# A change to a kernel

A Trainium2 kernel in Tile. Each change is traced through the code before it is run; then its result is given, and at the end why.

## The inputs

From the reference program:

~~~python
D_MODEL = 1024
BATCH = 1
SEQ = 256
DEPTH = 2
DEC_BATCH = 1
DEC_SEQ = 1024
PAST_LEN = 256
GRID_W = 64
N_HEADS = 8
N_KV = 2
HEAD_DIM = 64
GQA_G = N_HEADS // N_KV
ATT_W = N_HEADS * HEAD_DIM
KV_W = N_KV * HEAD_DIM
WINDOW = 128
BLOCK = 128
ROPE_BASE = 10000.0
LRU_W = 512
LRU_BLOCKS = 8
LRU_BD = LRU_W // LRU_BLOCKS
LRU_CONV = 4
LRU_C = 8.0
FNET_GROUPS = 4
FNET_W = 512
FNET_GD = FNET_W // FNET_GROUPS
HY_W = 512
HY_ORDER = 2
HY_CONV = 3
HY_BANDS = 16
HY_EMB = 1 + 2 * HY_BANDS
HY_HID = 64
HY_FILT = 2 * HY_ORDER * HY_W
HY_DECAY_MIN = math.log(100.0) / 1.5
HY_DECAY_MAX = math.log(100.0) / 0.3
EVEN_IN = ATT_W + 2 * KV_W + 2 * LRU_W
EVEN_OUT = ATT_W + LRU_W
ODD_IN = FNET_W + (HY_ORDER + 1) * HY_W
ODD_OUT = FNET_W + HY_W
D_FF = 4 * D_MODEL
N_MOD = 6
N_EVEN = (DEPTH + 1) // 2
N_ODD = DEPTH // 2
EPS = 1e-6
NEG = -1e30
kernel_name = 'hybrid_diffusion_prefix_step'
~~~

The reference program's inputs, by name, type and shape:

~~~text
x_prompt: float32 [1, 256, 1024]
x_sample: float32 [1, 1024, 1024]
c: float32 [1, 1024]
cache_k: float32 [1, 1, 256, 2, 64]
cache_v: float32 [1, 1, 256, 2, 64]
state_lru: float32 [1, 1, 2, 512]
c_ctx: float32 [1024]
mod_w: float32 [2, 1024, 6144]
mod_b: float32 [2, 6144]
norm_mix: float32 [2, 1024]
norm_mlp: float32 [2, 1024]
norm_final: float32 [1024]
mlp_w1: float32 [2, 1024, 4096]
mlp_w2: float32 [2, 4096, 1024]
ev_w_in: float32 [1, 1024, 1792]
ev_w_out: float32 [1, 1024, 1024]
attn_sink: float32 [1, 8]
lru_conv_w: float32 [1, 4, 512]
lru_conv_b: float32 [1, 512]
lru_w_r: float32 [1, 2, 8, 64, 64]
lru_b_r: float32 [1, 2, 512]
lru_w_i: float32 [1, 2, 8, 64, 64]
lru_b_i: float32 [1, 2, 512]
lru_lambda: float32 [1, 2, 512]
od_w_in: float32 [1, 1024, 2048]
od_w_out: float32 [1, 1024, 1024]
hy_conv_w: float32 [1, 3, 1536]
hy_conv_b: float32 [1, 1536]
hy_w1: float32 [1, 33, 64]
hy_b1: float32 [1, 64]
hy_w2: float32 [1, 64, 64]
hy_b2: float32 [1, 64]
hy_w3: float32 [1, 64, 2048]
hy_freq: float32 [1, 2, 64]
hy_log_decay: float32 [1, 2048]
hy_bias: float32 [1, 2, 512]
~~~

## The kernel

This version passes the check below. Parts that the changes do not touch are left out, as marked.

~~~python
import contextlib
import math
import numpy as np
import concourse.bass as bass
from concourse import mybir
F32 = mybir.dt.float32
F32R = mybir.dt.float32r
AF = mybir.ActivationFunctionType
ALU = mybir.AluOpType
AX = mybir.AxisListType
PSUM = bass.MemoryType.PSUM
DRAM = bass.MemoryType.DRAM
D = 1024
LP = 256
LS = 1024
NT = LP + LS
KD = D // 128
CH = [(0, 256, 0), (256, 512, 1), (768, 512, 1)]
HC = [(0, 258), (258, 512), (770, 512)]
HW = 1282
SLOTS = 24
HSLOTS = 8
EPS = 1e-6
RC = math.sqrt(0.5)
MAGIC = 12582912.0
TWO_PI = 2.0 * math.pi
C1 = 6.28125
C2 = TWO_PI - C1
FWD = {0: 0, 4: 1, 1: 2, 2: 5, 3: 8}
INV = {0: 11, 4: 13, 1: 15, 2: 18, 3: 21}
NBLK = 24
def _hi(a):
    u = np.ascontiguousarray(a, dtype=np.float32).view(np.uint32).astype(np.uint64)
    u = (u + 0x7FF + ((u >> 12) & 1)) & 0xFFFFF000
    return u.astype(np.uint32).view(np.float32)
def _split(a):
    h = _hi(a.astype(np.float32))
    l = _hi((a - h.astype(np.float64)).astype(np.float32))
    return h, l
# ... lines 40 to 42 left out
    def ph(f0):
        return 2 * np.pi * b[:, None] * (f0 + 8 * f[None, :]) / 2048.0
# ... lines 45 to 74 left out
def _const_arrays():
# ... lines 76 to 113 left out
    c["rope"] = np.stack([np.tile(cs, (2, 1)), np.tile(sn, (2, 1))], axis=1).astype(np.float32)
# ... lines 115 to 126 left out
def _pack(i):
    def A(x):
        return np.asarray(x)
# ... lines 130 to 138 left out
    def tiles(w):
        K, M = w.shape
        return w.reshape(K // 128, 128, M // 128, 128).transpose(2, 1, 0, 3).reshape(M // 128, 128, K)
    o["w1"] = np.stack([tiles(w) for w in A(i["mlp_w1"])])
# ... lines 143 to 160 left out
    def cht(v):
        return v.reshape(v.shape[:-1] + (v.shape[-1] // 128, 128))
# ... lines 163 to 192 left out
def f(ap):
    return ap.bitcast(F32)
def build(tc, a, out, dbg=None):
    nc = tc.nc
    V, S, G, T = nc.vector, nc.scalar, nc.gpsimd, nc.tensor
    ld = nc.sync.dma_start
    dbg = dbg or {}
    root = contextlib.ExitStack()
    cp = root.enter_context(tc.tile_pool(name="cp", bufs=1))
    tp = root.enter_context(tc.tile_pool(name="tp", bufs=4))
    wp = root.enter_context(tc.tile_pool(name="wp", bufs=2))
    gp = root.enter_context(tc.tile_pool(name="gp", bufs=SLOTS))
    dp = root.enter_context(tc.tile_pool(name="dp", bufs=1, space=DRAM))
    psum = {}
    def open_banks(pairs=0):
        st = contextlib.ExitStack()
        psum["pairs"] = pairs
        psum["b"] = st.enter_context(tc.tile_pool(name="pb", bufs=pairs or 6, space=PSUM))
        if pairs < 4:
            psum["t"] = st.enter_context(tc.tile_pool(name="pt", bufs=2, space=PSUM))
        psum["st"] = st
    def slot(name, shape, dt=F32, tag="g"):
        return gp.tile(shape, dt, tag=tag, name=name, bufs=SLOTS if tag == "g" else HSLOTS)
    def tmp(name, shape=(128, 512)):
        return tp.tile(list(shape), F32, tag="t", name=name)
    def pbank():
        return psum["b"].tile([128, 2, 512], F32, tag="d", name="pd")
    def bank():
        if psum["pairs"]:
            return pbank()[:, 0]
        return psum["b"].tile([128, 512], F32, tag="b", name="pb")
    def tbank():
        return psum["t"].tile([128, 512], F32, tag="t", name="pt")
    def const(name, shape):
        t = cp.tile(shape, F32, name="c_" + name)
        ld(t, a[name])
        return t
# ... lines 230 to 244 left out
    ones = cp.tile([128, 128], F32, name="ones")
    G.memset(ones, 1.0)
    kscr = dp.tile([2, 5, 2, 128, 1024], F32, name="kscr")
    kscp = dp.tile([2, 2, 2, 128, 512], F32, name="kscp")
    xscr = dp.tile([8, 128, NT], F32, name="xscr")
    bscr = dp.tile([2, 8, 128], F32, name="bscr")
    qscr = dp.tile([4, 128, NT], F32, name="qscr")
    lscr = dp.tile([4, 2, 128, 1283], F32, name="lscr")
    xmid = dp.tile([8, 128, NT], F32, name="xmid")
    uscr = dp.tile([7, 8, 128, 2, NT // 2], F32, name="uscr")
    yscr = dp.tile([8, 128, NT], F32, name="yscr")
    fscr = dp.tile([128, 10, 512], F32, name="fscr")
    x1scr = dp.tile([128, 10, 512], F32, name="x1scr")
    x2scr = dp.tile([4, 128, NT], F32, name="x2scr")
    def sub(eng, o, x, y):
        eng.tensor_tensor(o, x, y, ALU.subtract)
    def split(src, hi, lo, eng=None):
        S.copy(hi, src)
        sub(eng or V, lo, src, f(hi))
    def mm3(ps, seq):
        n = len(seq) * 3
        i = 0
        for (wh, wl), (mh, ml) in seq:
            for w, m in ((wh, mh), (wh, ml), (wl, mh)):
                T.matmul(ps, w, m, start=(i == 0), stop=(i == n - 1))
                i += 1
    WQ = 2
    GBP = (1, 1, 2, 1, 1)
    LDM = ld
    YM = 5
    st = cp.tile([128, 8, 32], F32, name="silu")
    mod = [[cp.tile([128, 8, 2], F32, name=f"mod{l}{i}") for i in range(6)] for l in range(2)]
    sg = cp.tile([128, 8, 2], F32, name="sg")
    G.memset(st, 0.0)
    S.activation(sg, cc, AF.Sigmoid)
    V.tensor_tensor(sg, sg, cc, ALU.mult)
    V.tensor_copy(st[:, :, 0:2], sg)
    def modulation_pe(i, bk=tbank, tags=("wr",)):
        mss = []
        for jj in range(2):
            ws = []
            for n in range(4):
                h, kk = divmod(n, 2)
                if len(tags) == 1:
                    w = slot("mw", [128, 4, 256], F32, "h")
                else:
                    w = wp.tile([128, 4, 256], F32, tag=tags[n % len(tags)], name="mw")
                (ld if len(tags) == 1 else LDM)(w.rearrange("p k c -> p (k c)"), a["mw"][4 * i + 2 * jj + h, kk])
                ws.append(w)
                if len(tags) == 1 or n == 3:
                    if n == 3 and len(tags) > 1:
                        yield
                    if len(tags) > 1 or n == 0:
                        ps = bk()
                    for m in (range(n, n + 1) if len(tags) == 1 else (3, 2, 1, 0)):
# ... lines 300 to 311 left out
        p2 = bk()
# ... lines 313 to 316 left out
    def modulation(l, which):
        for i in which:
            for hf in range(2):
                acc = cp.tile([128, 2, 512], F32, tag="macc", name="macc")
# ... lines 321 to 335 left out
                yield
    def drain(g):
        for _ in g:
            pass
    def pull(g, n=1):
        for _ in range(n):
            next(g, None)
    def mkcoef(name, l, sc, gi):
        t = cp.tile([128, 8, 2], F32, name=name)
        V.tensor_scalar(t, mod[l][sc], 1.0, None, ALU.add)
        V.tensor_tensor(t, t, gn[:, gi].unsqueeze(2).to_broadcast([128, 8, 2]), ALU.mult)
        return t
    ntab = [0]
    def load_tab(cls, inv, where):
# ... lines 350 to 352 left out
        for i in range(nb):
            if where in "gh":
                t = slot("tab", [128, 2, 512], F32R, where)
            else:
                tag = ("wr", "wh", "wl")[i if where == "w" else ntab[0] % 3]
                ntab[0] += 1
                t = wp.tile([128, 2, 512], F32R, tag=tag, name="tab")
# ... lines 360 to 362 left out
    def sp2(src, name, eng=None, tag="g"):
        hi, lo = slot(name + "h", [128, 2, 512], F32R, tag), slot(name + "l", [128, 2, 512], F32R, tag)
        split(src, hi, lo, eng)
        return hi, lo
# ... lines 367 to 369 left out
            def tb(blk, c0):
                return tab[blk][:, 0, kt * 256 + c0:kt * 256 + c0 + 128], tab[blk][:, 1, kt * 256 + c0:kt * 256 + c0 + 128]
# ... lines 372 to 381 left out
    def s4(name, tag="g"):
        return slot(name, [128, 2, 512], F32, tag)
    rcol = cp.tile([128, 2, 2, 4], F32, name="rcol")
    hbias = const("hbias", [128, 8])
    def hidden(filler, fa):
        hw2, hv, ntn, hw1 = fsm[:, 0:128], fsm[:, 128:132], fsm[:, 132:152], fsm[0:33, 152:216]
        zt = zts
# ... lines 389 to 424 left out
    def filt_begin(n):
        o = Filt()
        o.n, o.E, o.O, o.acc, o.w, o.s, o.tab = n, {}, {}, [None, None], {}, {}, {}
        o.ed = s4("ed") if n else hld0
        if n:
            ld(o.ed, a["hld"][:, :, n].to_broadcast([128, 2, 512]))
        else:
            S.activation(o.ed, o.ed, AF.Exp)
        r = s4("w3r")
        ld(r, a["hw3"][:, :, n])
        o.w3r = r
        return o
# ... lines 437 to 451 left out
        o.E[q], o.O[q] = e, od
# ... lines 453 to 462 left out
    def filt_sq(o, q):
        L = 0 if q else 1
        for i, src in enumerate((o.E[q], o.O[q])):
            sq = s4("fsq")
            S.activation(sq, src, AF.Square)
            if o.acc[L] is None:
                o.acc[L] = sq
            else:
                (G if i and q % 2 == 0 else V).tensor_tensor(o.acc[L], o.acc[L], sq, ALU.add)
    def filt_stats(o):
# ... lines 473 to 479 left out
        w = tp.tile([128, 4, 8], F32, tag="fv", name="fv", bufs=1)
# ... lines 481 to 497 left out
        ld(bscr[n], br)
    def filt_out(dst, cls, tab, Ar, Ai, nr):
        for ri in range(2):
            kt = slot("kt", [128, nr, 512])
            for m in range(nr):
                ps = bank()
                fwd_mm(ps, cls, tab, Ar, Ai, ri, m)
                S.copy(kt[:, m, :], ps)
            ld(dst[ri], kt.rearrange("p a b -> p (a b)"))
    def filt_pre(o, odd):
        E = V if o.n else G
# ... lines 509 to 528 left out
    def filt_s(o, cls):
        r, i = o.inp[cls] if cls < 5 else ((o.O if cls == 9 else o.E)[0], None)
        o.s[cls] = (sp2(r, "ar", None, "h"), sp2(i, "ai", V if o.n else G, "h") if i is not None else None)
    def filt_k(o, cls, tc_):
        Ar, Ai = o.s.pop(cls)
        if tc_ not in o.tab:
            o.tab = {tc_: load_tab(tc_, False, "w")}
        tab = o.tab[tc_]
        if cls < 5:
            nr = 1 if cls in (0, 4) else 2
            filt_out(kscr[o.n, cls, :, :, 0:512 * nr], cls, tab, Ar, Ai, nr)
        else:
            filt_out(kscp[o.n, tc_ // 4], tc_, tab, Ar, None, 1)
    class Norm:
        pass
    def norm_begin(coef, shift):
        s = Norm()
        s.coef, s.shift, s.acc, s.x, s.h = coef, shift, None, {}, {}
        return s
    def norm_tile(s, k, x, defer=False):
        sq = slot("nsq", [128, NT], F32, "h" if defer else "g")
        S.activation(sq, x, AF.Square)
        if s.acc is None:
            s.acc = sq
        else:
            G.tensor_tensor(s.acc, s.acc, sq, ALU.add)
        s.x[k] = x
        if s.coef is not None and not defer:
            norm_h(s, k)
    def norm_h(s, k):
        x = s.x[k]
        hi, lo = slot(f"hh{k}", [128, HW], F32R), slot(f"hl{k}", [128, HW], F32R)
        for si, (c0, d0, n) in enumerate(((0, 0, 256), (256, 258, 1024))):
            S.activation(hi[:, d0:d0 + n], x[:, c0:c0 + n], AF.Copy, scale=s.coef[:, k, si:si + 1])
            V.scalar_tensor_tensor(lo[:, d0:d0 + n], x[:, c0:c0 + n], s.coef[:, k, si:si + 1], f(hi[:, d0:d0 + n]), ALU.mult, ALU.subtract)
        split(s.shift[:, k, :], hi[:, 256:258], lo[:, 256:258])
        s.h[k] = hi, lo
    def norm_end(s):
# ... lines 567 to 569 left out
        w = tp.tile([128, 3, 10], F32, tag="nv", name="nv", bufs=2)
# ... lines 571 to 578 left out
        R = cp.tile([128, NT], F32, tag="R", name="R")
        for c0, N, _ in CH:
# ... lines 581 to 588 left out
    def wload(src, n=1024):
        raw = wp.tile([128, 1024], F32, tag="wr", name="wr")[:, 0:n]
        ld(raw, src)
        hi = wp.tile([128, 1024], F32R, tag="wh", name="wh")[:, 0:n]
        lo = wp.tile([128, 1024], F32R, tag="wl", name="wl")[:, 0:n]
        split(raw, hi, lo)
        return hi, lo
# ... lines 596 to 609 left out
    NC = [(c0, N) for c0, N, _ in CH]
    def bvec(ps):
        b = tp.tile([128, 2], F32, tag="bv", name="bv", bufs=4)
        S.copy(b, ps[0][:, 256:258])
        return b
    def evac(ps, R, dst, bias=True):
        b = bvec(ps)
        for c, (c0, N, s) in enumerate(CH):
            V.tensor_tensor(dst(c0, N), ps[c][:, 0:N], R[:, c0:c0 + N], ALU.mult)
        S.activation(dst(0, 256), dst(0, 256), AF.Identity, bias=b[:, 0:1])
        S.activation(dst(256, 1024), dst(256, 1024), AF.Identity, bias=b[:, 1:2])
    def update(ps, gate, m, xold, xnew):
        for c, (c0, N, s) in enumerate(CH):
            V.scalar_tensor_tensor(xnew[:, c0:c0 + N], ps[c][:, 0:N], gate[:, m, s:s + 1],
                                   xold[:, c0:c0 + N], ALU.mult, ALU.add)
    NH = NT // 2
    HN = [(0, 256), (256, 384)]
    NQ = NH // 2
    def acc_part(s, m, x, c0, c1, sq, last):
        if m == 0:
            S.activation(s.acc[:, c0:c1], x[:, c0:c1], AF.Square)
        else:
            S.activation(sq, x[:, c0:c1], AF.Square)
            (V if last else G).tensor_tensor(s.acc[:, c0:c1], s.acc[:, c0:c1], sq, ALU.add)
    def rms_part(s, c0, c1, dg):
        nb = (c1 - c0) // 128
        ps = tbank()
        for t in range(nb):
            T.matmul(ps[:, t:t + 1], s.acc[:, c0 + 128 * t:c0 + 128 * t + 128], ones[:, 0:1], start=True, stop=True)
        w = tp.tile([128, 3, 10], F32, tag="nv", name="nv", bufs=2)
        v, r, q = [w[:, i, 0:nb] for i in range(3)]
# ... lines 641 to 649 left out
                        r.unsqueeze(2).to_broadcast([128, nb, 128]), ALU.mult)
        for z in range(0, c1 - c0, 384):
            n = min(384, c1 - c0 - z)
            p2 = bank()
            T.matmul(p2[:, 0:n], ones, dg[:, z:z + n], start=True, stop=True)
            S.copy(s.R[:, c0 + z:c0 + z + n], p2[:, 0:n])
    LO, HI = slice(0, NH), slice(NH, NT)
    PIECES = ((0, 256, 0), (256, NH, 1))
    def mlp_begin(s, xt):
        s.B = {n: [None] * 4 for n in ("11", "21", "T2", "T1", "T3", "22", "T4")}
        s.y = []
        def b_op(n, i, src, sh, tag="g"):
            t = slot(f"B{n}{i}", [128, 2, NH], F32R, tag)
            ps = ((0, NH, sh),) if not isinstance(sh, tuple) else tuple((p0, p1, sh[si]) for p0, p1, si in PIECES)
            for p0, p1, b_ in ps:
                if b_ is None:
                    S.copy(t[:, 0, p0:p1], src[:, p0:p1])
                else:
                    S.activation(t[:, 0, p0:p1], src[:, p0:p1], AF.Identity, bias=b_)
            for p0, p1, b_ in ps:
                if b_ is None:
                    r = V.tensor_tensor(t[:, 1, p0:p1], src[:, p0:p1], f(t[:, 0, p0:p1]), ALU.subtract)
                else:
                    r = V.scalar_tensor_tensor(t[:, 1, p0:p1], src[:, p0:p1], b_, f(t[:, 0, p0:p1]), ALU.add, ALU.subtract)
            s.B[n][i] = t
            return r
        s.b_op = b_op
        def pair(k):
            return s.shift[:, k, 0:1], s.shift[:, k, 1:2]
        s.pair = pair
        for k in range(8):
            y = xt[k]
            for c0, c1, si in PIECES:
                V.scalar_tensor_tensor(y[:, c0:c1], y[:, c0:c1], s.coef[:, k, si:si + 1], s.R[:, c0:c1], ALU.mult, ALU.mult)
            if k < 4:
                b_op("11", k, y[:, LO], pair(k), "h")
            yield
    def mlp(l, xt, s, filler, nxt, final=False):
        PRE = 2
        R, B, b_op, pair = s.R, s.B, s.b_op, s.pair
        lo, hi = LO, HI
        sh = tp.tile([128, 4, 4], F32, tag="sd", name="sd", bufs=1)
        t1s, t2s, t3s, t4s = [sh[:, i] for i in range(4)]
        V.tensor_tensor(t1s, s.shift[:, 0:4, 1], s.shift[:, 0:4, 0], ALU.subtract)
        V.tensor_tensor(t2s, s.shift[:, 4:8, 1], t1s, ALU.subtract)
        V.tensor_tensor(t3s, s.shift[:, 4:8, 1], s.shift[:, 0:4, 1], ALU.subtract)
        V.tensor_tensor(t4s, s.shift[:, 4:8, 0], t2s, ALU.subtract)
        def after(ins, n):
            return tc.issue_after(ins[-n].ins) if len(ins) >= n else contextlib.nullcontext()
        nw = [0]
        def wtile(src, eng=None):
            t = wp.tile([128, 2, 512], F32R, tag=("wh", "wl")[nw[0] % 2], name="wt")
            nw[0] += 1
            S.copy(t[:, 0], src)
            sub(eng or V, t[:, 1], src, f(t[:, 0]))
            return t
        def wraw(src):
            r = wp.tile([128, 1024], F32, tag="wr", name="wr")
            ld(r, src)
            return r[:, 0:512], r[:, 512:1024]
        def wset(a11, a12, a21, a22, full):
            if full:
                yield wtile(a11)
            s1 = tmp("s1")
            G.tensor_tensor(s1, a21, a22, ALU.add)
            sub(G, a21, a11, a21)
            sub(G, a11, s1, a11)
            yield wtile(s1)
            yield wtile(a11)
            if full:
                yield wtile(a12)
            yield wtile(a21)
            sub(G, a12, a12, a11)
            yield wtile(a12)
            yield wtile(a22)
        def wprep():
            for j in range(16):
                yield from wset(*wraw(a["w1"][l, 2 * j]), *wraw(a["w1"][l, 2 * j + 1]), j >= PRE)
        def product(n, w, onto=None):
            ps = pbank() if onto is None else onto
            for k in range(4):
                for pi, (wi, hi_) in enumerate(((0, 0), (0, 1), (1, 0))):
                    for c in range(2):
                        T.matmul(ps[:, c, 0:NQ], w[:, wi, 128 * k:128 * k + 128], B[n][k][:, hi_, NQ * c:NQ * c + NQ],
                                 start=(onto is None and k == 0 and pi == 0), stop=(k == 3 and pi == 2), skip_group_check=True)
            return ps
        def q2(ps):
            return ps[:, :, 0:NQ]
        def h1(t):
            return t[:, lo].rearrange("p (a b) -> p a b", a=2)
        def h2(t):
            return t[:, hi].rearrange("p (a b) -> p a b", a=2)
        UN = {n: i for i, n in enumerate(("11", "21", "T1", "T2", "T3", "22", "T4"))}
        def keep(n, j, src):
            ld(uscr[UN[n], j // 2, :, j % 2], src)
        def act2(dst, src):
            S.activation(dst, src, AF.Relu)
            S.activation(dst, dst, AF.Square)
        def first(j, u0, w):
            x = product("11", w)
            S.copy(h1(u0), q2(x))
            return x
        def second(j, u0, w):
            V.tensor_tensor(h1(u0), h1(u0), q2(product("21", w)), ALU.add)
            act2(u0[:, lo], u0[:, lo])
            keep("11", j, u0[:, lo])
        wpre = []
        for j in range(PRE):
            wpre.append([wtile(x) for x in wraw(a["w1"][l, 2 * j])])
        los = []
        for i in range(4):
            los.append(b_op("21", i, xt[i + 4][:, lo], pair(i + 4)))
        u0s = [slot("u0", [128, NT], F32, "h") for _ in range(PRE)]
        xs = []
        for j in range(PRE):
            xs.append(first(j, u0s[j], wpre[j][0]))
            pull(s.rms)
        for j in range(PRE):
            second(j, u0s[j], wpre[j][1])
        for i in range(4):
            if i % 2 == 0:
                t2 = slot("t2", [128, 2, NH], F32, "h")
            p, q, z = xt[i], xt[i + 4], t2[:, i % 2]
            E = G if i == 3 else V
            with after(los, 1):
                E.tensor_tensor(p[:, hi], p[:, hi], R[:, hi], ALU.mult)
                sub(E, p[:, lo], p[:, hi], p[:, lo])
                E.tensor_tensor(q[:, hi], q[:, hi], R[:, hi], ALU.mult)
            sub(V, z, q[:, hi], p[:, lo])
            b_op("T2", i, z, (t2s[:, i:i + 1], s.shift[:, i + 4, 1:2]))
            sub(G, q[:, lo], q[:, lo], z)
        for i in range(4):
            b_op("T1", i, xt[i][:, lo], (t1s[:, i:i + 1], None))
        for i in range(4):
            p, q = xt[i], xt[i + 4]
            sub(G, p[:, hi], q[:, hi], p[:, hi])
            b_op("T3", i, p[:, hi], t3s[:, i:i + 1])
        for i in range(4):
            q = xt[i + 4]
            b_op("22", i, q[:, hi], s.shift[:, i + 4, 1:2])
            b_op("T4", i, q[:, lo], (t4s[:, i:i + 1], None), "h" if i == 3 else "g")
        wg = wprep()
        queue = []
        def nextw():
            while len(queue) < 4:
                w = next(wg, None)
                if w is None:
                    break
                queue.append(w)
            return queue.pop(0)
        for j in range(16):
            u0 = u0s[j] if j < PRE else slot("u0", [128, NT], F32, "h")
            x = xs[j] if j < PRE else first(j, u0, nextw())
            u1 = slot("u1", [128, NT], F32, "gh"[j % 2])
            z = product("T1", nextw())
            S.copy(h2(u1), q2(z))
            product("T2", nextw(), x)
            S.copy(h2(u0), q2(x))
            if j >= PRE:
                second(j, u0, nextw())
            product("T3", nextw(), x)
            V.tensor_tensor(h2(u1), h2(u1), q2(x), ALU.add)
            V.scalar_tensor_tensor(u1[:, hi], u1[:, hi], 0.0, u1[:, hi], ALU.max, ALU.mult)
            keep("22", j, u1[:, hi])
            product("22", nextw(), z)
            V.tensor_tensor(h2(u0), h2(u0), q2(z), ALU.add)
            V.scalar_tensor_tensor(u0[:, hi], u0[:, hi], 0.0, u0[:, hi], ALU.max, ALU.mult)
            sub(V, u0[:, lo], u0[:, hi], u0[:, lo])
            keep("T1", j, u0[:, lo])
            sub(G, u0[:, hi], u1[:, hi], u0[:, hi])
            keep("T3", j, u0[:, hi])
            sub(V, u1[:, hi], u1[:, hi], u0[:, lo])
            keep("T2", j, u1[:, hi])
            product("T4", nextw(), x)
            act2(h1(u1), q2(x))
            keep("21", j, u1[:, lo])
            sub(G, u1[:, lo], u1[:, lo], u1[:, hi])
            keep("T4", j, u1[:, lo])
            pull(filler, 4)
        drain(filler)
        psum["st"].close()
        open_banks(4)
        xt = []
        for m in (0, 1, 2, 3, 4, 5, 6, 7):
            t = slot(f"xm{l}{m}", [128, NT])
            ld(t, xmid[m])
            xt.append(t)
        g = mod[l][5]
        A11, A12, A21, A22 = range(4)
        def block(kk, b, tag="wr"):
            if tag == "wr":
                t = wp.tile([128, 1024], F32, tag="wr", name="wr")
            else:
                t = slot("wq", [128, 1024])
            ld(t, a["w2"][l, kk, b])
            return t
        s2 = [None] * 8
        def weights(n, kk):
            if n == "11":
                return block(kk, A11)
            if n == "21":
                return block(kk, A12)
            if n == "T4":
                return block(kk, A22)
            if n == "T2":
                s2[kk] = slot("s2", [128, 1024])
                p, q, r = block(kk, A21), block(kk, A22), block(kk, A11, "g")
                G.tensor_tensor(s2[kk], p, q, ALU.add)
                sub(V, s2[kk], s2[kk], r)
                return s2[kk]
            if n == "T3":
                p, q = block(kk, A11), block(kk, A21, "g")
                sub(G, q, p, q)
                return q
            if n == "T1":
                p, q = block(kk, A21), block(kk, A22, "g")
                G.tensor_tensor(q, p, q, ALU.add)
                return q
            p = block(kk, A12)
            sub(G, p, p, s2[kk])
            return p
        def addto(m, ps, half):
            x = xt[m]
            if half:
                V.scalar_tensor_tensor(h2(x), q2(ps), g[:, m, 1:2], h2(x), ALU.mult, ALU.add)
                return
            for z, z0, z1, si in ((0, 0, 256, 0), (0, 256, NQ, 1), (1, 0, NQ, 1)):
                o = x[:, NQ * z + z0:NQ * z + z1]
                V.scalar_tensor_tensor(o, ps[:, z, z0:z1], g[:, m, si:si + 1], o, ALU.mult, ALU.add)
        fin = norm_begin(None, None)
        if final:
            fin.acc = slot("nacc", [128, NT])
            fin.R = cp.tile([128, NT], F32, tag="R", name="R")
        def ssq(m, c0, c1, first, eng):
            if first:
                S.activation(fin.acc[:, c0:c1], xt[m][:, c0:c1], AF.Square)
            else:
                sq = slot("nsq", [128, c1 - c0])
                S.activation(sq, xt[m][:, c0:c1], AF.Square)
                eng.tensor_tensor(fin.acc[:, c0:c1], fin.acc[:, c0:c1], sq, ALU.add)
        ps = [None] * 4
        for n in ("11", "T2", "T3", "T4", "21", "T1", "22"):
# ... lines 892 to 894 left out
            for kk in range(8):
# ... lines 896 to 900 left out
                w = [wp.tile([128, 2, 512], F32R, tag="w" + x, name="wt") for x in "hl"]
# ... lines 902 to 935 left out
    def even_in(s, R, filler):
# ... lines 937 to 952 left out
        S.activation(e, e, AF.Exp, scale=-1.0)
# ... lines 954 to 975 left out
        FW = slice(2, 1285)
        def T5(n, tag="g"):
            return slot(n, [128, W2], F32, tag)
        def pc(c0):
            return 2 + c0 if c0 == 0 else 5 + c0
        def pads(t):
            for z0, zn in ((0, 2), (258, 3), (1285, 1)):
                G.memset(t[:, z0:z0 + zn], 0.0)
# ... lines 984 to 1065 left out
        def roped(t):
            for s0 in (0, 512):
                c0 = 256 + s0
                q = t[:, c0:c0 + 512]
                r1, r2 = tmp("r1"), tmp("r2")
                V.stream_shuffle(r1, q, smask)
                G.tensor_tensor(r1, r1, rope[1][:, s0:s0 + 512], ALU.mult)
                V.tensor_tensor(r2, q, rope[0][:, s0:s0 + 512], ALU.mult)
                G.tensor_tensor(q, r1, r2, ALU.add)
        def qkv(i, dst):
            w = wload(a["evi"][8 + i])
            ps = proj(w, 0, 128, hs, HC)
            evac(ps, R, lambda c0, N: dst[:, c0:c0 + N])
        def lru_all():
            for j in range(4):
                xc = T5("xc", "h")
                ld(xc[:, FW], lscr[j, 0])
                def late(j=j):
                    g = T5("g", "h")
                    ld(g[:, FW], lscr[j, 1])
                    return g
                yield
                yield from stage_b(j, xc, late, tbank)
        la = lru_all()
        live = [False]
        def step():
            pull(filler, 3)
            if live[0]:
                pull(la, LSTEP)
# ... lines 1095 to 1128 left out
    LSTEP = 13
    LAG = 4
    OA = True
    QN = 4
    QE = V
    def prep(p, qs, tag="g", eng=None, pieces=1):
        q = slot("q", [128, NT])
        ld(q, qscr[p])
        qs += [slot(f"qs{h}", [128, NT], F32R, tag) for h in range(2)]
        yield
        n = NT // pieces
        for h in range(2):
            own, oth = slice(64 * h, 64 * h + 64), slice(64 - 64 * h, 128 - 64 * h)
            for c in range(0, NT, n):
                S.copy(qs[h][own, c:c + n], q[own, c:c + n])
                sub(eng or V, qs[h][oth, c:c + n], q[own, c:c + n], f(qs[h][own, c:c + n]))
                yield
# ... lines 1146 to 1168 left out
    def attention(vt, at, ps_s, ps_t):
        k2, c2, cvt, mask, sink, nsink, qs = at
        def info(qb):
            t0 = qb * 128
            if qb < 2:
                return t0, 0, 256, False
            return t0, max(256, t0 - 128), min(NT, t0 + 256), True
        def tps():
            return ps_t.tile([128, 512], F32, tag="t", name="tps")
        o = [None] * 4
        def mods():
            for i in (4, 3):
                for _ in modulation_pe(i, tps, ("wr", "wr", "wh", "wl")):
                    for _ in range(YM):
                        yield
        mods = mods()
        class Chain:
            def __init__(self, eng):
                self.eng, self.last = eng, None
            def __getattr__(self, name):
                fn = getattr(self.eng, name)
                def call(*args, **kw):
                    with (contextlib.nullcontext() if self.last is None else tc.issue_after(self.last)):
                        r = fn(*args, **kw)
                    self.last = r.ins
                    return r
                return call
        PE, VE, AC = Chain(T), Chain(V), Chain(S)
        def unit(qb, p, qs):
# ... lines 1198 to 1201 left out
            tn = tp.tile([128, 16], F32, tag="tn", name="tn", bufs=8)
            mx, negm, ls, rl = tn[:, 0:2], tn[:, 4:6], tn[:, 6:10].rearrange("p (h c) -> p h c", h=2), tn[:, 12:14]
            s = ps_s.tile([128, 3, 512], F32, tag="s", name="s").rearrange("p a b -> p (a b)")
            def mm(lhs, rhs, z0, z1, c0, i):
                m = min(z1, (z0 // 512 + 1) * 512)
                PE.matmul(s[:, z0:m], lhs, rhs[:, c0:c0 + m - z0], start=(i == 0), stop=(i == 1))
                if m < z1:
                    mm(lhs, rhs, m, z1, c0 + m - z0, i)
# ... lines 1210 to 1285 left out
    def out_proj(wsrc, ys, l, xload, s, order):
        xt = [slot(f"x{l}{m}", [128, NT]) for m in range(8)]
        s.acc = slot("nacc", [128, NT], F32, "h")
        s.R = cp.tile([128, NT], F32, tag="R", name="R")
        prep = iter(())
        for h in range(2):
            for m in range(8):
                x = xt[m]
                if h == 0:
                    ld(x, xload(m))
                w = wload(wsrc[m])
                ps = proj(w, 0, 128, ys, [(NH * h + c0, N) for c0, N in HN], order=order)
                for c, (c0, N) in enumerate(HN):
                    z = slice(NH * h + c0, NH * h + c0 + N)
                    si = 1 if h + c else 0
                    V.scalar_tensor_tensor(x[:, z], ps[c][:, 0:N], mod[l][2][:, m, si:si + 1], x[:, z], ALU.mult, ALU.add)
                ld(xmid[m, :, NH * h:NH * h + NH], x[:, NH * h:NH * h + NH])
                sq = slot("nsq", [128, 2, NH], F32, "h")
                acc_part(s, m, x, NH * h, NH * h + NH, sq[:, 0], m == 7)
                if h:
                    S.activation(x[:, HI], x[:, HI], AF.Copy, scale=s.coef[:, m, 1:2])
                    if m < 2:
                        pull(s.rms)
                    else:
                        if m == 2:
                            prep = mlp_begin(s, xt)
                        pull(prep)
            S.activation(tp.tile([128, 1], F32, tag="dmy", name="dmy", bufs=1), s.acc[:, NH * h:NH * h + 1], AF.Sqrt)
            s.rms = rms_part(s, NH * h, NH * h + NH, sq[:, 1])
        drain(prep)
        return xt
    def odd_in(s, R, vt, h0, filler):
        hs = s.h
        hys = cp.tile([128, 48], F32, name="hys")
        ld(hys, a["hys"])
        hy2 = cp.tile([128, 8, 2, 4], F32, name="hy2")
# ... lines 1322 to 1340 left out
                def pc(c0):
                    return 1 + c0 if c0 == 0 else 3 + c0
# ... lines 1343 to 1354 left out
                def pc(c0):
                    return c0
# ... lines 1357 to 1377 left out
    def hyena(n, vt, Y):
# ... lines 1379 to 1381 left out
        keep, acc, inp, spec, tabs = {}, {}, {}, {}, {}
# ... lines 1383 to 1400 left out
        def kprod(ps, m, P):
            kr, ki, k3 = kq.pop(0)
            t1, t2 = s4("kp1", "h"), s4("kp2", "h")
            xr, xi = ps
            V.tensor_tensor(t1[:, 0], xr, kr, ALU.mult)
            V.tensor_tensor(t1[:, 1], xi, ki, ALU.mult)
            V.tensor_tensor(t2[:, 0], xr, ki, ALU.mult)
            V.tensor_tensor(t2[:, 1], xi, k3, ALU.mult)
            G.tensor_tensor(t1[:, 0], t1[:, 0], t1[:, 1], ALU.subtract)
            G.tensor_tensor(t2[:, 0], t2[:, 0], t2[:, 1], ALU.add)
            split(t1[:, 0], P[0][:, m], P[1][:, m])
            split(t2[:, 0], P[2][:, m], P[3][:, m])
# ... lines 1413 to 1442 left out
        def B(cls, prompt=False):
# ... lines 1444 to 1447 left out
            if nr == 1:
                p2 = [slot(nm, [128, 2, 512], F32R) for nm in ("pr", "pi")]
                P = [p2[i // 2][:, i % 2].unsqueeze(1) for i in range(4)]
            else:
                P = [slot(nm, [128, 2, 512], F32R) for nm in ("prh", "prl", "pih", "pil")]
# ... lines 1453 to 1488 left out
        def cpy(d):
            return lambda b, ps: S.copy(d[:, b], ps)
        def pm(plus, minus, src):
            def e(b, ps):
                for o, op in ((minus, ALU.subtract), (plus, ALU.add))[::-1 if minus is src else 1]:
                    V.tensor_tensor(o[:, b], src[:, b], ps, op)
            return e
        def C(cls):
            tab = tabs["I", cls]
            P = spec.pop((cls, False))
# ... lines 1499 to 1527 left out
        def F(cls):
            tabs["F", cls] = load_tab(cls, False, "r")
        def I(cls):
            tabs["I", cls] = load_tab(cls, True, "r")
# ... lines 1532 to 1567 left out
    def gate0(Y):
        for q in range(5):
            gx = s4("gx")
            ld(gx, x1scr[:, 2 * q:2 * q + 2, :])
            (V if q % 2 else G).tensor_tensor(Y[q], Y[q], gx, ALU.mult)
    def gate1(Y):
        ys = [(slot(f"hyh{j}", [128, NT], F32R), slot(f"hyl{j}", [128, NT], F32R)) for j in range(4)]
        for q in range(5):
            gx = slot("gx", [128, 4, 256])
            ld(gx, x2scr[:, :, 256 * q:256 * q + 256].rearrange("c p t -> p c t"))
            (V if q % 2 else G).tensor_tensor(gx, Y[q].rearrange("p a (b t) -> p (a b) t", t=256), gx, ALU.mult)
            for ct in range(4):
                split(gx[:, ct, :], ys[ct][0][:, 256 * q:256 * q + 256], ys[ct][1][:, 256 * q:256 * q + 256])
        return ys
# ... lines 1582 to 1601 left out
        def fe_w(i):
            return fe[:, 0, 128 * i:128 * i + 128], fe[:, 1, 128 * i:128 * i + 128]
        def f1(ct):
            cs = slice(128 * ct, 128 * ct + 128)
            def sq(g, tb):
                return [((g[0][:, b, cs], g[1][:, b, cs]), (tb[:, 0, 256 * b:256 * b + 256], tb[:, 1, 256 * b:256 * b + 256])) for b in range(2)]
# ... lines 1608 to 1617 left out
            def ev(o, src, view=lambda z: z):
                S.copy(view(xh[:, o[0]:o[1]]), src)
                sub(V, view(xl[:, o[0]:o[1]]), src, view(f(xh[:, o[0]:o[1]])))
            def v2(z):
                return z.rearrange("p (c f) -> p c f", c=2)
# ... lines 1623 to 1643 left out
            def pm(dst_p, dst_m, uu, vv):
                V.tensor_tensor(dst_p, uu, vv, ALU.add)
                V.tensor_tensor(dst_m, uu, vv, ALU.subtract)
# ... lines 1647 to 1662 left out
    def split_all(src, nm):
        r = []
        for j in range(4):
            h, l = slot(f"{nm}h{j}", [128, NT], F32R), slot(f"{nm}l{j}", [128, NT], F32R)
            split(src[j], h, l, G if j % 2 else V)
            r.append((h, l))
        return r
    def dump(name, ts, cols=None):
        if name in dbg:
            for k, t in enumerate(ts):
                ld(dbg[name][k], t)
    with root:
        open_banks()
        def mods_pe():
            for i in (1, 0, 2):
                yield from modulation_pe(i)
# ... lines 1679 to 1684 left out
        def gen(o):
            for q in range(5):
                if q == 0 and o.n:
                    filt_w(o, 0, ntn)
                filt_m(o, q, hst)
                if q < 4 and o.n:
                    filt_w(o, q + 1, ntn)
                if q:
                    filt_sq(o, q - 1)
                yield
            filt_sq(o, 4)
            yield
        for _ in gen(fa):
# ... lines 1698 to 1703 left out
        def xnorm(n):
            for k in range(nk[0], nk[0] + n):
                x = slot("x0", [128, NT])
                ld(x, a["x"][k])
                norm_tile(n0, k, x)
            nk[0] += n
        def dft(o, fill):
            filt_s(o, 5)
            filt_s(o, 9)
            filt_pre(o, False)
            filt_k(o, 5, 0)
            filt_s(o, 0)
# ... lines 1716 to 1719 left out
            filt_s(o, 2)
            filt_pre(o, True)
            filt_k(o, 4, 4)
            fill(1)
# ... lines 1724 to 1731 left out
        def fa_fill(i):
            if i == 0:
                filt_stats(fa)
                S.activation(fb.ed, fb.ed, AF.Exp)
                fb.w3 = sp2(fb.w3r, "w3")
            pull(gb, GBP[i])
        def fb_fill(i):
            xnorm((1, 2, 2, 2, 1)[i])
            if i == 2:
                filt_stats(fb)
# ... lines 1742 to 1744 left out
        vt, at_ = even_in(n0, norm_end(n0), fill)
        drain(fill)
        psum["st"].close()
        with contextlib.ExitStack() as at:
            attention(vt, at_, *[at.enter_context(tc.tile_pool(name=f"pa{i}", bufs=2, space=PSUM)) for i in range(2)])
        open_banks(3)
        ys = [None] * 8
        for k in (4, 5, 6, 7, 0, 1, 2, 3):
            t = slot("yraw", [128, NT])
# ... lines 1754 to 1758 left out
        n1 = norm_begin(mkcoef("cf1", 0, 4, 2), mod[0][3])
        xt = out_proj(a["evo"], ys, 0, lambda m: a["x"][m], n1, [4, 5, 6, 7, 0, 1, 2, 3])
        dump("xm0", xt)
        n2 = norm_begin(None, None)
        n2.coef, n2.shift = cp.tile([128, 8, 2], F32, name="cf2"), mod[1][0]
        def fill2():
            yield from modulation(0, (5,))
            yield from modulation(1, (1, 0))
            V.tensor_scalar(n2.coef, mod[1][1], 1.0, None, ALU.add)
            V.tensor_tensor(n2.coef, n2.coef, gn[:, 1].unsqueeze(2).to_broadcast([128, 8, 2]), ALU.mult)
        xt = mlp(0, xt, n1, fill2(), n2)
        for m in range(8):
            ld(xscr[m], xt[m])
        dump("xl0", xt)
        vt, Y = [], []
        h0 = hyena(0, vt, Y)
        fill = modulation(1, (2, 4, 3, 5))
        odd_in(n2, norm_end(n2), vt, h0, fill)
        drain(fill)
        fn = fnet()
        pull(h0, 4)
        pull(fn)
        drain(h0)
        pull(fn)
        gate0(Y)
        Y1 = []
        h1 = hyena(1, Y, Y1)
        pull(fn)
        for _ in range(3):
            pull(h1)
            pull(fn)
        drain(fn)
        drain(h1)
        Y = Y1
        ysf = []
        for k in range(4):
            t = slot("yraw", [128, NT])
            ld(t, yscr[k])
            ysf.append((slot(f"fyh{k}", [128, NT], F32R), slot(f"fyl{k}", [128, NT], F32R)))
            split(t, *ysf[k], G if k % 2 else V)
        ysh = gate1(Y)
        dump("yh", [f(t[0]) for t in ysh])
        dump("yf", [f(t[0]) for t in ysf])
        n3 = norm_begin(mkcoef("cf3", 1, 4, 3), mod[1][3])
        psum["st"].close()
        open_banks(3)
        xt = out_proj(a["odo"], ysf + ysh, 1, lambda m: xscr[m], n3, None)
        dump("xm1", xt)
        mlp(1, xt, n3, iter(()), None, True)
        psum["st"].close()
_OUTS = {
    "y": (8, 128, NT),
# ... lines 1811 to 1814 left out
def kernel(**inputs):
    import concourse.bacc as _bacc
    import concourse.tile as _tile
    from concourse.bass_utils import run_bass_kernel_spmd as _run
    arrs = dict(_pack(inputs))
    arrs.update(_const_arrays())
    nc = _bacc.Bacc("TRN2", target_bir_lowering=False, num_devices=1)
    arrays, a, out = {}, {}, {}
    for name, v in arrs.items():
        v = np.ascontiguousarray(v, dtype=np.float32)
        arrays[f"in_{name}_dram"] = v
        a[name] = nc.dram_tensor(f"in_{name}_dram", v.shape, F32, kind="ExternalInput").ap()
    for name, shape in _OUTS.items():
        out[name] = nc.dram_tensor(f"out_{name}_dram", shape, F32, kind="ExternalOutput").ap()
    with _tile.TileContext(nc, schedule_with_timeline_sim=True) as tc:
        build(tc, a, out)
    r = _run(nc, [arrays], core_ids=[0]).results[0]
# ... lines 1832 to 1838 left out
~~~

## The check

Each version is built for the chip and then run in the instruction-level simulator with its race detector on. The run must end, and the outputs must be finite and agree with the reference within bounds. A version can fail by a data race, a semaphore race, a deadlock, NaN or inf, wrong values, a read of memory that it has not written, or a refusal by the build. The simulator fills memory that was never written with NaN and refuses most reads of bytes that still belong to an earlier tile. Tile gives a tile its slot at its first write; tiles of one tag take their slots in the order in which the code first writes them, while other ready work may be reordered; a deadlock over slots is found when the kernel is built.

## Change 1, to the kernel above

~~~diff
--- before.py
+++ after.py
@@ -222,6 +222,8 @@
             return pbank()[:, 0]
         return psum["b"].tile([128, 512], F32, tag="b", name="pb")
     def tbank():
+        if psum["pairs"] == 4:
+            return pbank()[:, 0]
         return psum["t"].tile([128, 512], F32, tag="t", name="pt")
     def const(name, shape):
         t = cp.tile(shape, F32, name="c_" + name)
@@ -251,6 +253,7 @@
     qscr = dp.tile([4, 128, NT], F32, name="qscr")
     lscr = dp.tile([4, 2, 128, 1283], F32, name="lscr")
     xmid = dp.tile([8, 128, NT], F32, name="xmid")
+    pscr = dp.tile([4, 128, NT // 2], F32, name="pscr")
     uscr = dp.tile([7, 8, 128, 2, NT // 2], F32, name="uscr")
     yscr = dp.tile([8, 128, NT], F32, name="yscr")
     fscr = dp.tile([128, 10, 512], F32, name="fscr")
@@ -650,7 +653,7 @@
                         r.unsqueeze(2).to_broadcast([128, nb, 128]), ALU.mult)
         for z in range(0, c1 - c0, 384):
             n = min(384, c1 - c0 - z)
-            p2 = bank()
+            p2 = tbank()
             T.matmul(p2[:, 0:n], ones, dg[:, z:z + n], start=True, stop=True)
             S.copy(s.R[:, c0 + z:c0 + z + n], p2[:, 0:n])
     LO, HI = slice(0, NH), slice(NH, NT)
@@ -685,7 +688,7 @@
                 b_op("11", k, y[:, LO], pair(k), "h")
             yield
     def mlp(l, xt, s, filler, nxt, final=False):
-        PRE = 2
+        PRE = 4
         R, B, b_op, pair = s.R, s.B, s.b_op, s.pair
         lo, hi = LO, HI
         sh = tp.tile([128, 4, 4], F32, tag="sd", name="sd", bufs=1)
@@ -694,8 +697,6 @@
         V.tensor_tensor(t2s, s.shift[:, 4:8, 1], t1s, ALU.subtract)
         V.tensor_tensor(t3s, s.shift[:, 4:8, 1], s.shift[:, 0:4, 1], ALU.subtract)
         V.tensor_tensor(t4s, s.shift[:, 4:8, 0], t2s, ALU.subtract)
-        def after(ins, n):
-            return tc.issue_after(ins[-n].ins) if len(ins) >= n else contextlib.nullcontext()
         nw = [0]
         def wtile(src, eng=None):
             t = wp.tile([128, 2, 512], F32R, tag=("wh", "wl")[nw[0] % 2], name="wt")
@@ -703,10 +704,24 @@
             S.copy(t[:, 0], src)
             sub(eng or V, t[:, 1], src, f(t[:, 0]))
             return t
-        def wraw(src):
-            r = wp.tile([128, 1024], F32, tag="wr", name="wr")
+        def wraw(src, tag="wr"):
+            r = wp.tile([128, 1024], F32, tag="wr", name="wr") if tag == "wr" else slot("wg", [128, 1024])
             ld(r, src)
             return r[:, 0:512], r[:, 512:1024]
+        def wpair(ab):
+            for q in range(5):
+                for a11, a12, a21, a22 in ab:
+                    if q == 0:
+                        s1 = tmp("s1")
+                        G.tensor_tensor(s1, a21, a22, ALU.add)
+                        sub(G, a21, a11, a21)
+                        sub(G, a11, s1, a11)
+                        yield wtile(s1)
+                    elif q == 3:
+                        sub(G, a12, a12, a11)
+                        yield wtile(a12)
+                    else:
+                        yield wtile((a11, a11, a21, None, a22)[q])
         def wset(a11, a12, a21, a22, full):
             if full:
                 yield wtile(a11)
@@ -723,7 +738,8 @@
             yield wtile(a12)
             yield wtile(a22)
         def wprep():
-            for j in range(16):
+            yield from wpair(ab)
+            for j in range(2, 16):
                 yield from wset(*wraw(a["w1"][l, 2 * j]), *wraw(a["w1"][l, 2 * j + 1]), j >= PRE)
         def product(n, w, onto=None):
             ps = pbank() if onto is None else onto
@@ -753,36 +769,52 @@
             V.tensor_tensor(h1(u0), h1(u0), q2(product("21", w)), ALU.add)
             act2(u0[:, lo], u0[:, lo])
             keep("11", j, u0[:, lo])
-        wpre = []
-        for j in range(PRE):
-            wpre.append([wtile(x) for x in wraw(a["w1"][l, 2 * j])])
-        los = []
+        def wpre(j):
+            return [wtile(x) for x in wraw(a["w1"][l, 2 * j])]
+        def pre_first(j):
+            w = wpre(j)
+            u = slot("up", [128, NT])
+            x = product("11", w[0])
+            S.copy(h2(u), q2(x))
+            ld(pscr[j], u[:, hi])
+            return w, u, x
+        def pre_second(j, w, u, x):
+            product("21", w[1], x)
+            act2(h1(u), q2(x))
+            keep("11", j, u[:, lo])
+        w0 = [wpre(j) for j in range(2)]
         for i in range(4):
-            los.append(b_op("21", i, xt[i + 4][:, lo], pair(i + 4)))
-        u0s = [slot("u0", [128, NT], F32, "h") for _ in range(PRE)]
+            b_op("21", i, xt[i + 4][:, lo], pair(i + 4))
+        u0s = [slot("u0", [128, NT], F32, "h") for _ in range(2)]
         xs = []
-        for j in range(PRE):
-            xs.append(first(j, u0s[j], wpre[j][0]))
-            pull(s.rms)
-        for j in range(PRE):
-            second(j, u0s[j], wpre[j][1])
+        for j in range(2):
+            xs.append(first(j, u0s[j], w0[j][0]))
+            if j == 0:
+                pull(s.rms)
+        second(0, u0s[0], w0[0][1])
+        second(1, u0s[1], w0[1][1])
+        drain(s.rms)
+        p2 = pre_first(2)
+        p3 = pre_first(3)
+        ab = [wraw(a["w1"][l, 2 * j], t) + wraw(a["w1"][l, 2 * j + 1], t) for j, t in enumerate(("wr", "g"))]
+        for i in range(4):
+            p = xt[i]
+            V.tensor_tensor(p[:, hi], p[:, hi], R[:, hi], ALU.mult)
+            sub(V, p[:, lo], p[:, hi], p[:, lo])
+            b_op("T1", i, p[:, lo], (t1s[:, i:i + 1], None))
+        pre_second(2, *p2)
+        pre_second(3, *p3)
         for i in range(4):
             if i % 2 == 0:
                 t2 = slot("t2", [128, 2, NH], F32, "h")
             p, q, z = xt[i], xt[i + 4], t2[:, i % 2]
-            E = G if i == 3 else V
-            with after(los, 1):
-                E.tensor_tensor(p[:, hi], p[:, hi], R[:, hi], ALU.mult)
-                sub(E, p[:, lo], p[:, hi], p[:, lo])
-                E.tensor_tensor(q[:, hi], q[:, hi], R[:, hi], ALU.mult)
+            V.tensor_tensor(q[:, hi], q[:, hi], R[:, hi], ALU.mult)
             sub(V, z, q[:, hi], p[:, lo])
             b_op("T2", i, z, (t2s[:, i:i + 1], s.shift[:, i + 4, 1:2]))
-            sub(G, q[:, lo], q[:, lo], z)
-        for i in range(4):
-            b_op("T1", i, xt[i][:, lo], (t1s[:, i:i + 1], None))
+            sub(V, q[:, lo], q[:, lo], z)
         for i in range(4):
             p, q = xt[i], xt[i + 4]
-            sub(G, p[:, hi], q[:, hi], p[:, hi])
+            sub(V, p[:, hi], q[:, hi], p[:, hi])
             b_op("T3", i, p[:, hi], t3s[:, i:i + 1])
         for i in range(4):
             q = xt[i + 4]
@@ -797,38 +829,71 @@
                     break
                 queue.append(w)
             return queue.pop(0)
-        for j in range(16):
-            u0 = u0s[j] if j < PRE else slot("u0", [128, NT], F32, "h")
-            x = xs[j] if j < PRE else first(j, u0, nextw())
+        def c22(j, u0, u1, add):
+            if u0 is not None:
+                V.tensor_tensor(u1[:, hi], u1[:, hi], u0[:, hi], ALU.add)
+            V.tensor_tensor(h2(u1), h2(u1), q2(add), ALU.add)
+            V.scalar_tensor_tensor(u1[:, hi], u1[:, hi], 0.0, u1[:, hi], ALU.max, ALU.mult)
+            keep("22", j, u1[:, hi])
+        def c12(j, u0, u1, z, dst):
+            V.tensor_tensor(dst.rearrange("p (a b) -> p a b", a=2), h2(u0), q2(z), ALU.add)
+            V.scalar_tensor_tensor(dst, dst, 0.0, dst, ALU.max, ALU.mult)
+            sub(V, u0[:, lo], dst, u0[:, lo])
+            keep("T1", j, u0[:, lo])
+            sub(G, dst, u1[:, hi], dst)
+            keep("T3", j, dst)
+            sub(V, u1[:, hi], u1[:, hi], u0[:, lo])
+            keep("T2", j, u1[:, hi])
+        def c21(j, dst, u1):
+            keep("21", j, dst)
+            sub(G, dst, dst, u1[:, hi])
+            keep("T4", j, dst)
+        def group(js, u0, u1, x, pre):
+            z = [product("T1", nextw()) for _ in js]
+            for i, j in enumerate(js):
+                S.copy(h2(u1[i]), q2(z[i]))
+            for i, j in enumerate(js):
+                product("T2", nextw(), x[i])
+                S.copy(h2(u0[i]), q2(x[i]))
+                if not pre:
+                    second(j, u0[i], nextw())
+            for i, j in enumerate(js):
+                product("T3", nextw(), x[i])
+                c22(j, None, u1[i], x[i])
+            for i, j in enumerate(js):
+                product("22", nextw(), z[i])
+                c12(j, u0[i], u1[i], z[i], u0[i][:, hi])
+            for i, j in enumerate(js):
+                product("T4", nextw(), x[i])
+                act2(h1(u1[i]), q2(x[i]))
+                c21(j, u1[i][:, lo], u1[i])
+        group((0, 1), u0s, [slot("u1", [128, NT], F32, "gh"[j]) for j in range(2)], xs, True)
+        pull(filler, 8)
+        for j in range(2, PRE):
+            u0 = slot("u0", [128, NT], F32, "h")
+            ld(u0[:, lo], uscr[UN["11"], j // 2, :, j % 2])
+            ld(u0[:, hi], pscr[j])
             u1 = slot("u1", [128, NT], F32, "gh"[j % 2])
             z = product("T1", nextw())
             S.copy(h2(u1), q2(z))
-            product("T2", nextw(), x)
-            S.copy(h2(u0), q2(x))
-            if j >= PRE:
-                second(j, u0, nextw())
-            product("T3", nextw(), x)
-            V.tensor_tensor(h2(u1), h2(u1), q2(x), ALU.add)
-            V.scalar_tensor_tensor(u1[:, hi], u1[:, hi], 0.0, u1[:, hi], ALU.max, ALU.mult)
-            keep("22", j, u1[:, hi])
+            x = product("T2", nextw())
+            V.tensor_tensor(h2(u0), h2(u0), q2(x), ALU.add)
+            x = product("T3", nextw())
+            c22(j, u0, u1, x)
             product("22", nextw(), z)
-            V.tensor_tensor(h2(u0), h2(u0), q2(z), ALU.add)
+            c12(j, u0, u1, z, u1[:, lo])
+            product("T4", nextw(), x)
+            V.tensor_tensor(h2(u0), h2(u0), q2(x), ALU.add)
             V.scalar_tensor_tensor(u0[:, hi], u0[:, hi], 0.0, u0[:, hi], ALU.max, ALU.mult)
-            sub(V, u0[:, lo], u0[:, hi], u0[:, lo])
-            keep("T1", j, u0[:, lo])
-            sub(G, u0[:, hi], u1[:, hi], u0[:, hi])
-            keep("T3", j, u0[:, hi])
-            sub(V, u1[:, hi], u1[:, hi], u0[:, lo])
-            keep("T2", j, u1[:, hi])
-            product("T4", nextw(), x)
-            act2(h1(u1), q2(x))
-            keep("21", j, u1[:, lo])
-            sub(G, u1[:, lo], u1[:, lo], u1[:, hi])
-            keep("T4", j, u1[:, lo])
+            c21(j, u0[:, hi], u1)
+            pull(filler, 4)
+        for j in range(PRE, 16):
+            u0 = slot("u0", [128, NT], F32, "h")
+            u1 = slot("u1", [128, NT], F32, "gh"[j % 2])
+            x = first(j, u0, nextw())
+            group((j,), [u0], [u1], [x], False)
             pull(filler, 4)
         drain(filler)
-        psum["st"].close()
-        open_banks(4)
         xt = []
         for m in (0, 1, 2, 3, 4, 5, 6, 7):
             t = slot(f"xm{l}{m}", [128, NT])
@@ -1747,7 +1812,7 @@
         psum["st"].close()
         with contextlib.ExitStack() as at:
             attention(vt, at_, *[at.enter_context(tc.tile_pool(name=f"pa{i}", bufs=2, space=PSUM)) for i in range(2)])
-        open_banks(3)
+        open_banks(4)
         ys = [None] * 8
         for k in (4, 5, 6, 7, 0, 1, 2, 3):
             t = slot("yraw", [128, NT])
@@ -1801,7 +1866,7 @@
         dump("yf", [f(t[0]) for t in ysf])
         n3 = norm_begin(mkcoef("cf3", 1, 4, 3), mod[1][3])
         psum["st"].close()
-        open_banks(3)
+        open_banks(4)
         xt = out_proj(a["odo"], ysf + ysh, 1, lambda m: xscr[m], n3, None)
         dump("xm1", xt)
         mlp(1, xt, n3, iter(()), None, True)
~~~

### Trace

1. Hunks in diff order.
- `tbank()` returns `pbank()[:, 0]` when `pairs == 4` (PSUM tag "d").
- `pscr` is a DRAM tile [4,128,640].
- `rms_part` takes `p2` from `tbank()`.
- `PRE` goes from 2 to 4; `after` is removed.
- `wraw` gets a tag; `wpair` prepares weights for j=0,1, with two "wr" and two "g" raw tiles.
- `wprep` starts with `wpair(ab)`, then runs j=2..15.
- The preamble gains `pre_first`/`pre_second` for j=2,3 (tag "g" `up`, `pscr`), the T1 loop moves before T2, and several G operations become V.
- The main loop splits into `group((0,1))`, a loop over j=2,3, and j=4..15.
- The close and reopen of PSUM before the w2 half goes; both `open_banks(3)` become 4.

2. PSUM space. `open_banks(4)` gives four [128,2,512] fp32 tiles, 4 KiB or two banks each, so 8 banks. `if pairs < 4` leaves out the "t" pool. Before the second `open_banks(4)`, the old pool is closed by `psum["st"].close()`; before the first, it was closed ahead of attention, whose pools close with their `with`. The stale `psum["t"]` is not reached by `tbank`, since `psum["pairs"] == 4`. The bodies of `proj`, `modulation` and part of `rms_part` are left out. This closes on the printed allocation lines.

3. PSUM tag "d" by hand. `first(0)` takes x0, and the `rms` pull may take `ps`. `first(1)` takes x1. `second(0)` and `second(1)` each take one tile, freed by a V add. Even with `ps` held to `drain(s.rms)`, three are held and the fourth rotates. After the drain x0 and x1 are held, and `pre_first(2)` and `pre_first(3)` take the other two: four of four. Does anything ask for a fifth before a release? Next PSUM work is `product("21", w[1], x)` onto x2 and x3, then `act2(h1(u), q2(x))`, the last reader. Then `group` takes z0 and z1: four again, and T2, T3, 22 and T4 all go onto held tiles. j=2: z, x(T2), x(T3) make three. j=4..15: x, z and the "21" product make three. No cycle here.

4. Accumulation. `start` is true only for `onto is None`, k=0, pi=0, once for each c, and each c is its own bank. Per the Trainium skill's PSUM page, the start clears bits of its own 2 KiB bank in the written quadrants only. In `pre_first`, x is P11; "21" adds to it without start. No other tile shares these banks.

5. Weight order. `wpair` yields for q=0..4: s1(0), s1(1), a11(0), a11(1), a21(0), a21(1), a12(0), a12(1), a22(0), a22(1). `group((0,1),…,True)` consumes T1,T1,T2,T2,T3,T3,22,22,T4,T4. The in-place changes match `wset`: a21 = a11−a21, a11 = s1−a11, a12 −= a11. For j=2,3 `full` is `j >= PRE`, false: five tiles s1,a11,a21,a12,a22 against T1,T2,T3,22,T4. For j=4: a11 (`first`), s1, a11, a12 (`second`), a21, a12, a22, which is the order inside `group((j,))`. For j=15 the generator ends with exactly its seven tiles; `nextw` tolerates the end. No mismatch.

6. Slots "wh"/"wl", two each. `w0` fills all four. wpre(2) needs `first(0)` and `second(0)` done; wpre(3) needs `first(1)` and `second(1)` done; all come earlier. The fifth `wpair` tile needs product T1(0), already emitted. The two "wr" slots go to `ab` after wpre(2) and wpre(3) raws are read. The j=2 raws wait for the last reads of ab[0].

7. Tag "g", 24 slots. Start: xt 8, B21 4 = 12. `up` twice = 14, `wg` twice = 16, T1 four = 20. `pre_second` frees both `up`: 18. T2 four: 22. Each T3_i takes one and frees xt[i]: 22. B22_0 makes 23, T4_0 24, xt[4] freed 23, B22_1 24, and T4_1 asks for a 25th. Does this deadlock? The two `wg` tiles are the only early candidates for release, and their readers come later in the code. The first is last read at q=3 (weight tile 8), the second at q=4 (tile 10). Tile 10 takes the place of tile 6, so it needs product T3(1).

8. Following that chain. T3(1) needs B "T3" (already written), x1, and `S.copy(h2(u0[1]), q2(x1))`, where `u0s` is tag "h" and allocated. T1 needs B "T1" and two PSUM slots, freed by `pre_second`. T2 needs B "T2". The blocked `S.copy(h2(u1[0]), …)` needs a g slot, but no T2 or T3 product waits on it: "22" is the first to go onto z. The raw changes use "t" (four) and "wh"/"wl". So tiles 5 to 10 can be made without a g slot, as ready work passes the blocked B write. Then: first `wg` freed, T4_1 24, xt[5] freed 23, B22_2 24; second `wg` freed, T4_2 24, xt[6] freed 23, B22_3 24, T4_3 in "h", xt[7] freed 23, u1(0) 24. There is a stall but no cycle. Steady state is 23 B tiles plus one u1, which is 24.

9. Tag "h", eight slots. B11 four, `s.acc`, last `nsq`, u0 two = 8. The drain of rms frees two; two `t2` tiles refill and free. T4_3 makes 7, u1(1) 8. After the group u0(0), u0(1) and u1(1) go. j=3: 5 + u0(2) + u0(3) + u1(3) = 8. It fits.

10. Values for j=2,3. `pscr[j]` gets u.hi = P11; `uscr[0, 1, :, j%2]` gets relu² of P11+P21. Both are written before the reloads, at the same indices, 640 wide; both are pool tiles, so their dependencies are tracked. u0.hi = P11+T2; `c22` gives T1+P11+T2+T3, as before. `c12` writes u1.lo = P11+T2+T1+22 first, then differences. T4 goes onto T3, and u0.hi + (T3+T4) is the former x. `c21` keeps "21" and "T4". u1.lo is written before it is read.

11. Values for groups. x is copied to u0.hi after T2 and before T3; z is copied to u1.hi before 22. u0.lo is the activated c11 from `second`. Each V operation has at most one PSUM input; G operations touch SBUF only, so operands are legal.

12. Moved operands. The T1 loop multiplies p.hi by `R[:, hi]` after `drain(s.rms)` and forms p.lo before T2 reads it; T3 overwrites p.hi later. B11 was taken from p.lo in `mlp_begin`. `after` carried only an issue ordering, while data order stays with tracked accesses. `ab` is assigned before the generator's first `next`.

13. Fillers: 8 + 2·4 + 12·4 = 64 pulls, as 16·4 before, then `drain`. The w2 half finds pairs 4 as before, with w1 tiles all read.

14. Weighing. No wrong value or missing writer was found. The riskiest point is the g-slot overshoot at T4_1, closed by `wpair`'s last reads depending only on T1–T3 products. The riskiest new access is the `pscr[j]` reload, closed by `ld(pscr[j], u[:,hi])` in `pre_first`. The forecast is a pass, with a slot deadlock as the main residual risk.

Verdict before the run: it passes the check (chance of passing: 77 in 100).

### Result

The version passed the check. It also gave the right result on a Trainium2 chip.

## Why change 1 passed

A near version deadlocked:

~~~text
DeadlockException: Deadlock detected!
Tile wg_7039 (needed by I-7040, InstDMACopy from kernel.py::709) is waiting for a slot of tag 'g' of pool 'gp' (bufs=24); all of that tag's slots are held by B210_6642, B211_6647, B212_6652, B213_6657, B220_6999, B221_7007, B222_7015, B223_7023, BT10_6869, BT11_6876, BT12_6883, BT13_6890, BT20_6952, BT21_6960, BT22_6969, BT23_6977, BT30_6984, BT31_6988, BT32_6992, BT33_6996, BT40_7002, BT41_7010, BT42_7018, wg_7037.
Tile wr_7472 (needed by I-7473, InstDMACopy from kernel.py::709) is waiting for a slot of tag 'wr' (without tag= or offset=, a tile's tag is its name) of pool 'wp' (bufs=2); all of that tag's slots are held by wr_7269, wr_7271.
[cut]
~~~

From that version to this one:

~~~diff
--- before.py
+++ after.py
@@ -709,9 +709,5 @@
             ld(r, src)
             return r[:, 0:512], r[:, 512:1024]
-        def wpair():
-            ab = []
-            for j in range(2):
-                tag = ("wr", "g")[j]
-                ab.append(wraw(a["w1"][l, 2 * j], tag) + wraw(a["w1"][l, 2 * j + 1], tag))
+        def wpair(ab):
             for q in range(5):
                 for a11, a12, a21, a22 in ab:
@@ -743,5 +739,5 @@
             yield wtile(a22)
         def wprep():
-            yield from wpair()
+            yield from wpair(ab)
             for j in range(2, 16):
                 yield from wset(*wraw(a["w1"][l, 2 * j]), *wraw(a["w1"][l, 2 * j + 1]), j >= PRE)
@@ -801,4 +797,5 @@
         p2 = pre_first(2)
         p3 = pre_first(3)
+        ab = [wraw(a["w1"][l, 2 * j], t) + wraw(a["w1"][l, 2 * j + 1], t) for j, t in enumerate(("wr", "g"))]
         for i in range(4):
             p = xt[i]
~~~

Tag `"g"` could most easily have broken. Once the B operands are written, 23 B tiles stay in its 24 slots until the last products.

In the near version `wpair()` called `wraw(..., "g")` inside the generator. It first ran at `nextw()`, after every `b_op`. The message shows the result: B21, B22, BT1, BT2 and BT3 four each, BT4 three, and `wg_7037` make 24, so `wg_7039` never gets a slot. No B tile can leave, because its last reader comes at `j` = 15, and the weights for those products come in the generator's order behind weights made from that raw tile. The blocked `wr_7472` is likely downstream.

The passing version writes `ab = [wraw(...)...]` before the T1 loop, when 14 slots are in use, so both `wg` tiles get slots. The shortage moves to B T4_1, which asks for a 25th slot. The tiles it waits for can leave: the last reads of `wg`, at `q == 3` and `q == 4`, need only the T1, T2 and T3 products, whose B operands are already written.

The deciding rule is the check's: a slot is given at first write, in code order within a tag. The message confirms the holders.

The trace in hindsight. Steps 7 and 8 decided it. They found the 25th request at T4_1 and followed both `wg` releases to weight tiles 8 and 10, with tile 10 waiting only on product T3(1). Recounted: 12, 14, 16, 20, 18, 22, then 24 at T4_0, and a steady 23 B tiles plus one u1. The near message lists the same 23 B tiles. Steps 5, 9 and 13 also recount correctly (seven tiles for j=4, eight "h" slots, 64 pulls). Step 2 leans on left-out bodies of `proj`, `modulation` and `rms_part`, and step 3 on the last. The pass settles the slot and value doubts; the chip run gave the right result too.

To carry over. When long-lived tiles nearly fill a tag, check where a lazy generator first writes its short-lived tiles of that tag. Where the long-lived ones leave too few slots for those needed at once, and no other tag or larger `bufs` is used, the short-lived ones must get slots first, and their last reads must not all depend on a tile still waiting for a slot that only they can free.
